# A change to a kernel

A Trainium2 kernel in Tile. Each change is traced through the code before it is run; then its result is given, and at the end why.

## The inputs

From the reference program:

~~~python
D_MODEL = 1024
BATCH = 1
SEQ = 512
DEPTH = 2
N_MIXERS = 2
N_GLA_LAYERS = (DEPTH + 1) // 2
N_SWA_LAYERS = DEPTH // 2
GLA_HEADS = 4
GLA_DK = D_MODEL // 2
GLA_DV = D_MODEL
GLA_HK = GLA_DK // GLA_HEADS
GLA_HV = GLA_DV // GLA_HEADS
GLA_GATE_RANK = 16
GLA_GATE_NORMALIZER = 16.0
GLA_CHUNK = 64
GLA_IN = 2 * GLA_DK + 2 * GLA_DV + GLA_GATE_RANK
SWA_HEAD_DIM = 64
SWA_Q_HEADS = D_MODEL // SWA_HEAD_DIM
SWA_GROUP = 8
SWA_KV_HEADS = SWA_Q_HEADS // SWA_GROUP
SWA_WINDOW = 128
SWA_BLOCK = SWA_WINDOW
SWA_IN = (SWA_Q_HEADS + 2 * SWA_KV_HEADS) * SWA_HEAD_DIM
D_FF = 4 * D_MODEL
NORM_EPS = 1e-6
POOL_WINDOWS = (2, 4, 8, 16)
POOL_GROUP = D_MODEL // 8
POOL_WIDTH = POOL_GROUP * len(POOL_WINDOWS)
SSM_D_INNER = D_MODEL
SSM_HEAD_DIM = 64
SSM_HEADS = SSM_D_INNER // SSM_HEAD_DIM
SSM_GROUPS = 2
SSM_STATE = 128
SSM_CONV = 4
SSM_CHUNK = 128
SSM_CONV_DIM = SSM_D_INNER + 2 * SSM_GROUPS * SSM_STATE
EVEN_IN = POOL_WIDTH + SSM_D_INNER + SSM_CONV_DIM + SSM_HEADS
def setup_inputs(seed=0):
    out = dict(first_inputs(seed))
    for name, value in second_inputs(seed + 1).items():
        if name != "x":
            out[name + "_2"] = value
    return out
def setup_inputs(seed=0):
    import zlib
    import numpy as np
    out = dict(_drawn_inputs(seed))
    spreads = {}
    factors = {'gla_b_gate_up': 8.0,
     'swa_sinks': 7.274,
     'pool_scale_2': 3.714,
     'conv_b_2': 8.0,
     'd_skip_2': 8.0,
     'ssm_norm_w_2': 4.522,
     'q_norm_w_2': 8.0,
     'kv_norm_w_2': 5.023,
     'fgate_b_2': 29.944}
    for name, (base, spread) in spreads.items():
        noise = np.random.default_rng([zlib.crc32(name.encode()), seed]).standard_normal(out[name].shape)
        drawn = base * np.exp(spread * noise) if base else spread * noise
        out[name] = __import__('jax').numpy.asarray(drawn.astype(out[name].dtype))
    for name, factor in factors.items():
        out[name] = (out[name] * factor).astype(out[name].dtype)
    return out
~~~

## The kernel

This version passes the check below. Parts that the changes do not touch are left out, as marked.

~~~python
import numpy as np
import concourse.bass as bass
import concourse.tile as tile
from concourse import mybir
F32 = mybir.dt.float32
BF16 = mybir.dt.bfloat16
F32R = mybir.dt.float32r
U32 = mybir.dt.uint32
AF = mybir.ActivationFunctionType
ALU = mybir.AluOpType
P, T, D, NT = 128, 512, 1024, 4
NEG = -1.0e30
ALPHA = 4.0 ** 0.25
GLA_IN, SWA_IN, EVEN_IN, ODD_IN, DFF, DFF2 = 3088, 1280, 3088, 2344, 4096, 2816
def _consts():
    parts, at = [], {}
# ... lines 17 to 19 left out
        at[name] = (sum(p.shape[1] for p in parts), a.shape[1])
        parts.append(b)
    i = np.arange(P)
    same = (i[:, None] // 64) == (i[None, :] // 64)
# ... lines 24 to 43 left out
VCOLS = {}
# ... lines 45 to 54 left out
def _cvec(x):
    out = np.zeros((P, NV), np.float32)
    def put(name, a):
        c0, k = VCOLS[name]
# ... lines 59 to 92 left out
WSHAPES = {"gla_w_in": (1, D, GLA_IN), "gla_w_out": (1, D, D), "swa_w_in": (1, D, SWA_IN), "swa_w_out": (1, D, D),
# ... lines 94 to 97 left out
class Weights:
# ... lines 99 to 107 left out
    def pack(self, x):
        out = {}
        for stream, specs in self.specs.items():
            flat = np.empty(self.size[stream], np.float32)
            o = 0
            for parts, l, rows, ku, w in specs:
                b = np.concatenate([np.asarray(x[s])[l][rows][:, c] for s, c in parts], 1)
# ... lines 115 to 117 left out
            out[stream] = flat
        return out
STREAMS = {"gla_in": ["gla_w_in"], "gla_out": ["gla_w_out"], "swa_in": ["swa_w_in"], "swa_out": ["swa_w_out"],
           "up0": ["mlp_w_up"], "up1": ["mlp_w_up"], "dn0": ["mlp_w_down"], "dn1": ["mlp_w_down"],
           "ev_in": ["even_w_in_2"], "ev_out": ["even_w_out_2"], "od_in": ["odd_w_in_2"], "uq": ["w_uq_2"],
           "ukv": ["w_ukv_2"], "od_out": ["odd_w_out_2"], "gu0": ["ffn_w_gate_2", "ffn_w_up_2"],
# ... lines 124 to 140 left out
class _Rows:
    def __init__(self, tiles):
        self.tiles = tiles
    def __getitem__(self, i):
        return self.tiles[i[1]][(i[0],) + tuple(i[2:])]
class Net:
    def __init__(self, tc, I, out, weights, stack):
        self.tc, self.nc, self.I, self.out, self.W = tc, tc.nc, I, out, weights
        pool = lambda name, bufs, **k: stack.enter_context(tc.tile_pool(name=name, bufs=bufs, **k))
        self.pw = pool("w", 1)
        self.ps = pool("ps", 4, space=bass.MemoryType.PSUM)
        self.pc = pool("c", 1)
        self.n = 0
        self.raws = ["raw", "raw", "wb", "wb"]
        nc = self.nc
        self.const = self.pc.tile([P, CONSTS.shape[1]], F32, name="const")
        self.cv = self.pc.tile([P, NV], F32, name="cv")
# ... lines 158 to 164 stand in the diff
        return self.const[:, o : o + n]
    def swm(self):
        o = CAT["upper"][0]
        return self.const[:, o : o + 1024].rearrange("p (a c) -> p a c", a=2)[:, :, :P]
    def cam(self, n):
        o = CAT["evm"][0]
        return self.const[:, o - n : o]
    def v(self, name, k):
        return self.cv[:, VCOLS[name][0] + k : VCOLS[name][0] + k + 1]
    def nm(self, s):
        self.n += 1
        return f"{s}_{self.n}"
# ... lines 177 to 183 stand in the diff
        return self.pw.tile([P, 512], dt, tag="w", name=self.nm("w"), bufs=12)
    def sm(self, n=16, bufs=12):
        return self.pw.tile([P, 16], F32, tag="sm", name=self.nm("sm"), bufs=bufs)[:, :n]
    def junk(self):
        return self.pw.tile([P, 512], BF16, tag="junk", name=self.nm("junk"), bufs=1)
    def small(self):
        b = self.pw.tile([P, 56], F32, tag="small", name=self.nm("small"), bufs=1)
        r = BROWS.index("small")
        self.nc.gpsimd.dma_start(b, self.I["bvec"][r : r + 1, :56].to_broadcast([P, 56]))
        return b
    def bcast(self, name):
        b = self.pw.tile([P, D], F32, tag="wb", name=self.nm("wb"), bufs=2)
        r = BROWS.index(name)
        self.nc.gpsimd.dma_start(b, self.I["bvec"][r : r + 1, :].to_broadcast([P, D]))
        return b
    def split(self, hi, lo, src, scale=None, bias=None):
        nc = self.nc
        if bias is not None:
            a = nc.scalar.activation(hi, src, AF.Identity, bias=bias)
            b = nc.vector.scalar_tensor_tensor(out=lo, in0=src, scalar=bias, in1=hi.bitcast(F32), op0=ALU.add, op1=ALU.subtract)
        elif scale is not None:
            a = nc.scalar.activation(hi, src, AF.Copy, scale=scale)
            b = nc.vector.scalar_tensor_tensor(out=lo, in0=src, scalar=scale, in1=hi.bitcast(F32), op0=ALU.mult, op1=ALU.subtract)
        else:
            a = nc.scalar.copy(hi, src)
            b = nc.vector.tensor_tensor(out=lo, in0=src, in1=hi.bitcast(F32), op=ALU.subtract)
        return a, b
    def mm(self, out, a, b, first, last):
        self.nc.tensor.matmul(out, a, b, start=first, stop=last)
    def mm3(self, out, ah, al, bh, bl, first, last):
        self.mm(out, ah, bh, first, False)
        self.mm(out, ah, bl, False, False)
        self.mm(out, al, bh, False, last)
    def spare(self):
        t = self.big().rearrange("p a c -> p (a c)")
        return [(t[:, 2048 * i : 2048 * i + 1024], t[:, 2048 * i + 1024 : 2048 * i + 2048]) for i in range(2)]
    def unit(self, stream, parts, l, ks, scale=None, rowmap=None, room=None):
        nc = self.nc
        rows = np.concatenate([np.arange(k * P, (k + 1) * P) for k in ks])
        if rowmap is not None:
            rows = rowmap[rows]
        ku = len(ks)
        off, w = self.W.block(stream, parts, l, rows, ku)
        n = ku * w
        tag = self.raws.pop(0) if self.raws else "raw"
        raw = self.pw.tile([P, 1024], F32, tag=tag, name=self.nm(tag), bufs=2)[:, :n]
        nc.sync.dma_start(raw, self.I["w_" + stream][off : off + P * n].rearrange("(p c) -> p c", p=P))
        if room is None:
            room = [self.pw.tile([P, 1024], F32R, tag=x, name=self.nm(x), bufs=4) for x in ("whi", "wlo")]
        h_, l_ = room
        f = lambda q, a, b: (h_[:, q * w + a : q * w + b], l_[:, q * w + a : q * w + b])
        if scale is None:
            self.split(h_[:, :n], l_[:, :n], raw)
        else:
            for q, k in enumerate(ks):
                self.split(*f(q, 0, w), raw[:, q * w : q * w + w], scale=None if scale is None else scale(k))
        return f
    def units(self, stream, parts, l, korder, scale=None, rowmap=None):
        w = sum(len(c) for _, c in parts)
        ku = 1
        while ku * 2 * w <= 1024 and ku * 2 <= len(korder):
            ku *= 2
# ... lines 246 to 259 stand in the diff
                tok = slice(256 * th, 256 * th + 256)
                for j in range(N):
                    r = self.bank("ga"[j % 2])[: ws[j], :256]
                    for ks, f in us:
                        for q, k in enumerate(ks):
                            self.mm3(r, *f(q, o[j], o[j + 1]), hi[:, k, tok], lo[:, k, tok], k == 0, k == K - 1)
                    evac(j, r, 256 * th, 256 * th + 256)
                    if j in (1, 2):
                        xT.trace(j + 2)
            return
        bs = [self.bank(tag) for _ in tiles]
        for ks, load in us:
            f = load()
            last = ks[-1] == K - 1
            for j, q in [(j, q) for j in range(N) for q in range(len(ks))] if last else [(j, q) for q in range(len(ks)) for j in range(N)]:
                k = ks[q]
                self.mm3(bs[j][: ws[j]], *f(q, o[j], o[j + 1]), hi[:, k], lo[:, k], k == 0, k == K - 1)
                if k == K - 1:
                    evac(j, bs[j][: ws[j]], 0, T)
    def mmt(self, out, act, w, first, last):
        (ah, al), (wh, wl) = act, w
        self.mm(out, ah, wh, first, False)
        self.mm(out, ah, wl, False, False)
        self.mm(out, al, wh, False, last)
    def gemm_b(self, stream, l, parts, xT, evac, scale=None, tokens=False, K=8, tag="g"):
        hi, lo = xT
        us = self.units(stream, parts, l, list(range(K)), scale)
        w = sum(len(c) for _, c in parts)
        def one(b, t, f, q, k):
            tok = slice(t * P, t * P + P)
            self.mmt(b[:, :w], (hi[:, k, tok], lo[:, k, tok]), f(q, 0, w), k == 0, k == K - 1)
            if k == K - 1:
                evac(t, b[:, :w])
        if tokens:
            us_, us = list(us), []
            for i, (ks, load) in enumerate(us_):
                if i % 2 == 0 and i < 4:
                    xT.trace(1 + i // 2)
                us.append((ks, load()))
            xT.rest()
            for t in range(NT):
                b = self.bank("g")
                for i, (ks, f) in enumerate(us):
                    if t > 0 and i == len(us) // 2:
                        xT.trace(t + 2)
                    for q, k in enumerate(ks):
                        one(b, t, f, q, k)
            return
        bs = [self.bank(tag) for _ in range(NT)]
        for ks, load in us:
            f = load()
            last = ks[-1] == K - 1
            for t, q in [(t, q) for t in range(NT) for q in range(len(ks))] if last else [(t, q) for q in range(len(ks)) for t in range(NT)]:
                one(bs[t], t, f, q, ks[q])
    def bias_rows(self, name):
        nc = self.nc
        b = self.pw.tile([P, D], F32R, tag="wb", name=self.nm("wb"), bufs=2)
# ... lines 317 to 325 left out
    def out_gemm(self, stream, src, l, K, act, bound, scale=None, rowmap=None, order1=None, bias=None):
        banks = {}
        for half in range(2):
            order = list(range(K)) if half == 0 or order1 is None else order1
            us = list(self.units(stream, [(src, np.arange(512) + 512 * half)], l, order, scale, rowmap))
# ... lines 331 to 345 left out
            rooms = self.spare() + self.spare() if half else [None]
# ... lines 347 to 355 left out
    def rstd(self, ss, n, eps, cols=1):
        r = self.sm(cols)
        self.nc.gpsimd.tensor_scalar(out=r, in0=ss, scalar1=1.0 / n, scalar2=eps, op0=ALU.mult, op1=ALU.add)
        r2 = self.sm(cols)
        self.nc.gpsimd.tensor_tensor(out=r2, in0=r, in1=self.half[:, :cols], op=ALU.pow)
        return r2
    def sumsq2(self, a, b, both=False):
        nc = self.nc
        ss = self.sm(2)
        for i, src in enumerate((a, b)):
            if both and i == 1:
                nc.vector.tensor_tensor_reduce(out=self.w(), in0=src, in1=src, scale=1.0, scalar=0.0, op0=ALU.mult, op1=ALU.add,
                                               accum_out=ss[:, 1:2])
# ... lines 369 to 373 left out
    def to_xT(self, t, halves, xT):
        nc = self.nc
        hi, lo = xT
        tok = slice(t * P, t * P + P)
        for h in range(2):
# ... lines 379 to 383 left out
            ks = slice(4 * h, 4 * h + 4)
            self.split(hi[:, ks, tok], lo[:, ks, tok], b.rearrange("p (k c) -> p k c", k=4))
    def pre(self, t, xT, norm, both=False):
# ... lines 387 to 407 left out
    def post_ln(self, t, pa, pb, g, b):
# ... lines 409 to 415 left out
        mv = self.sm(2)
# ... lines 417 to 429 left out
        xT = None if nxt == "end" else self.new_xT()
# ... lines 431 to 436 left out
        bound.xT = xT or XT(None, None)
        return bound, xT
    def start(self, norm):
        nc = self.nc
        xT = self.new_xT()
        load = lambda t: nc.sync.dma_start(self.x[t], self.I["x"][t * P : t * P + P, :])
# ... lines 443 to 455 left out
        xT.rest = rest
        return xT
    def ffn(self, xT, kind, l, post, nxt):
        nc = self.nc
        mlp = kind == "mlp"
        K = 32 if mlp else 22
        hs = [self.big(F32) for _ in range(-(-K // 8))]
        h = lambda k: hs[k // 8][:, k % 8]
        scale = (lambda k: self.v(f"mlppre{l}", k)) if mlp else None
        col = lambda n: np.arange(n * P, n * P + P)
        for g in range(8 if mlp else 11):
            if mlp:
                tiles = [("mlp_w_up", col(4 * g + j)) for j in range(4)]
                def evac(j, b, t0, t1):
# ... lines 470 to 472 left out
            else:
                tiles = [(s, col(2 * g + j)) for s in ("ffn_w_gate_2", "ffn_w_up_2") for j in range(2)]
                def evac(j, b, t0, t1):
# ... lines 476 to 482 left out
        src, stream = ("mlp_w_down", f"dn{l}") if mlp else ("ffn_w_down_2", f"fd{l}")
        bs = {(hf, t): self.bank("ga"[hf]) for hf in range(2) for t in range(NT)}
        def one(hf, t, k, ah, al, w):
            tok = slice(t * P, t * P + P)
            self.mmt(bs[hf, t], (ah[:, tok], al[:, tok]), w, k == 0, k == K - 1)
        late, rooms = [], []
        for i in range(K // 2):
            hl = []
            for k in (2 * i, 2 * i + 1):
                hh, ll = self.w(F32R), self.w(F32R)
                self.split(hh, ll, h(k))
                hl.append((hh, ll))
            for hf in range(2):
                if i >= K // 2 - 2 and not rooms:
                    rooms = self.spare()
# ... lines 498 to 512 left out
    def gla(self, xT, post, nxt):
        nc = self.nc
        scale = lambda k: self.v("mixpre0", k)
        src = "gla_w_in"
        ar = np.arange
# ... lines 518 to 521 left out
        oT = self.new_xT()
# ... lines 523 to 549 left out
        def ev_qk(names):
            def ev(j, b, t0, t1):
                kind, h = names[j]
                if kind == "q":
                    nc.vector.scalar_tensor_tensor(out=E[h], in0=b, scalar=float(128 ** -0.5), in1=E[h], op0=ALU.mult, op1=ALU.mult)
                else:
                    nc.vector.tensor_tensor(out=Ei[h], in0=b, in1=Ei[h], op=ALU.mult)
            return ev
        def qk(names):
            tiles = [(src, ar(P) + h * P + (0 if n == "q" else 512)) for n, h in names]
            self.gemm_a("gla_in", 0, tiles, xT, ev_qk(names), scale)
        def v_half(i, tokens=False):
            def ev(t, b):
                nc.scalar.copy(vv[:, t, 512 * i : 512 * i + 512], b)
            self.gemm_b("gla_in", 0, [(src, 1024 + 512 * i + ar(512))], xT, ev, scale, tokens=tokens)
        def g_half(i):
            def ev(t, b):
                nc.scalar.activation(gg[:, t, 512 * i : 512 * i + 512], b, AF.Silu)
            self.gemm_b("gla_in", 0, [(src, 2048 + 512 * i + ar(512))], xT, ev, scale)
        def head(h):
# ... lines 570 to 588 left out
            for n in range(7):
# ... lines 590 to 592 left out
                rows = slice(64 * (n % 2), 64 * (n % 2) + 64)
# ... lines 594 to 601 left out
            at = self.w()
# ... lines 603 to 605 left out
            ss = self.sm(4)
            obs = []
            for t in range(NT):
# ... lines 609 to 612 left out
                tok = slice(t * P, t * P + P)
                self.mm(r, at[:, tok], vv[:, t, hc], True, False)
                if t > 0:
                    self.mm(r, qz[0][:, tok], Sn(2 * t), False, False)
                self.mm(r, qz[1][:, tok], Sn(2 * t + 1), False, True)
                nc.scalar.activation(self.junk()[:, :256], r, AF.Square, accum_out=ss[:, t : t + 1])
            r_ = self.rstd(ss, 256, 1e-6, 4)
            on = []
            for t in range(NT):
                if t % 2 == 0:
                    on.append(self.w())
                c = slice((t % 2) * 256, (t % 2) * 256 + 256)
                nc.vector.scalar_tensor_tensor(out=on[-1][:, c], in0=obs[t // 2][:, c], scalar=r_[:, t : t + 1], in1=gg[:, t, hc], op0=ALU.mult, op1=ALU.mult)
            for j in range(2):
                b = self.bank("a")
                for t in range(NT):
                    c0 = (t % 2) * 256 + j * P
                    nc.tensor.transpose(b[:, t * P : t * P + P], on[t // 2][:, c0 : c0 + P], self.ident)
                self.split(oT[0][:, 2 * h + j], oT[1][:, 2 * h + j], b)
# ... lines 632 to 639 left out
        self.gemm_a("gla_in", 0, [(src, 3072 + ar(16))], xT, ev_glr, scale)
# ... lines 641 to 644 left out
        head(0)
        head(1)
        qk([("q", 2), ("k", 2), ("q", 3), ("k", 3)])
        v_half(1)
        g_half(1)
        head(2)
        head(3)
        bound, xT2 = self.bounder(post, nxt)
        act = lambda k, t: (oT[0][:, k, t * P : t * P + P], oT[1][:, k, t * P : t * P + P])
        self.out_gemm("gla_out", "gla_w_out", 0, 8, act, bound, scale=lambda k: self.v("gnorm", k % 2), order1=[6, 7, 0, 1, 2, 3, 4, 5])
        return xT2
    def swa(self, xT, post, nxt):
        nc = self.nc
        scale = lambda k: self.v("mixpre1", k)
        src = "swa_w_in"
        small = self.small()
# ... lines 661 to 667 stand in the diff
                n = names[j]
                if n == "k":
                    self.split(kh[:, t0:t1], kl[:, t0:t1], b, bias=self.v("swab", 8))
                elif n == "v":
                    vT = self.w()[:, : t1 - t0]
                    nc.scalar.activation(vT, b, AF.Identity, bias=self.v("swab", 9))
# ... lines 674 to 686 stand in the diff
                bk = self.bank("a")
                p = self.s()
                ps.append(p)
                k0 = max(b - 1, 0) * P
                nk = b * P + P - k0
                for hh in range(2):
                    rows = slice(64 * hh, 64 * hh + 64)
                    r = bk[:, 256 * hh : 256 * hh + nk]
                    pr = p[:, 256 * hh : 256 * hh + nk]
                    qs = slice(b * P, b * P + P)
                    self.mm3(r, qh[rows, j, qs], ql[rows, j, qs], kh[rows, k0 : k0 + nk], kl[rows, k0 : k0 + nk], True, True)
                    i = 2 * b + hh
                    m = self.swm() if b else self.c("causal")
                    v = (lambda a: a.rearrange("p (a c) -> p a c", a=2)) if b else (lambda a: a)
                    nc.vector.tensor_tensor_reduce(out=v(pr), in0=v(r), in1=m, scale=-0.125, scalar=nsink[:, 2 * j + hh : 2 * j + hh + 1],
                                                   op0=ALU.add, op1=ALU.min, accum_out=nm[:, i : i + 1])
                    nc.scalar.activation(pr, pr, AF.Exp, scale=-1.0, bias=nm[:, i : i + 1], accum_out=den[:, i : i + 1])
            def norm():
                es = self.sm(8)
                nc.vector.tensor_tensor(out=es.rearrange("p (b h) -> p b h", h=2), in0=nm.rearrange("p (b h) -> p b h", h=2),
# ... lines 707 to 710 left out
                for b in range(4):
                    for hh in range(2):
                        i = 2 * b + hh
                        pr = ps[b][:, 256 * hh : 256 * hh + (256 if b else P)]
                        nc.vector.tensor_scalar(out=pr, in0=pr, scalar1=den[:, i : i + 1], scalar2=None, op0=ALU.mult)
            return ps, [lambda b=b: block(b) for b in range(4)] + [norm]
        def values(j, ps):
            o, pT = [], {}
            def tr(kt):
                nq = 256 if kt < 3 else P
                bk = self.bank("a")
                for hh in range(2):
                    c0 = 256 * hh
                    nc.tensor.transpose(bk[:, c0 : c0 + P], ps[kt][:, c0 + (P if kt else 0) : c0 + (P if kt else 0) + P], self.ident)
                    if kt < 3:
                        nc.tensor.transpose(bk[:, c0 + P : c0 + 256], ps[kt + 1][:, c0 : c0 + P], self.ident)
                pth, ptl = self.w(F32R), self.w(F32R)
                v = lambda a: a.rearrange("p (a c) -> p a c", a=2)[:, :, :nq]
                self.split(v(pth), v(ptl), v(bk))
                pT[kt] = pth, ptl, nq
# ... lines 731 to 748 stand in the diff
        late = []
        def pair(j):
            nonlocal late
            if j < 8:
                ps, steps = scores(j)
# ... lines 754 to 760 stand in the diff
            if j < 6:
                proj([j + 2])
        bound, xT2 = self.bounder(post, nxt)
        act = lambda k, t: (oT[0][:, k, t * P : t * P + P], oT[1][:, k, t * P : t * P + P])
        self.out_gemm("swa_out", "swa_w_out", 0, 8, act, bound, rowmap=SWA_ROWS, order1=[7, 6, 0, 1, 2, 3, 4, 5], bias=bias)
        return xT2
    def even(self, xT, post, nxt):
        nc = self.nc
        src = "even_w_in_2"
        ar = np.arange
        small = self.small()
        tm = lambda a: a.rearrange("p a c -> p (a c)").rearrange("p (t c) -> p t c", t=NT)
        h8 = lambda a: a.rearrange("p (e c) -> p e c", c=64)
        b8 = lambda a: a.unsqueeze(2).to_broadcast([P, 8, 64])
        z, xs, ub = tm(self.big(F32)), None, None
        cst = self.w(F32R)
        identr, evmr, selr = cst[:, 0:128], cst[:, 128:256], self.selr[:64]
        nc.scalar.copy(identr, self.ident)
# ... lines 779 to 782 left out
        dt, da, nacs, eacs, dst, cd, t0_, t1_ = [sc[:, 64 * i : 64 * i + 64] for i in range(8)]
        Bm, Cm, Bt, cbT, prev = {}, {}, {}, {}, {}
        def z_half(i, tokens=False):
            def ev(t, b):
                nc.scalar.activation(z[:, t, 512 * i : 512 * i + 512], b, AF.Silu)
            self.gemm_b("ev_in", 0, [(src, 512 + 512 * i + ar(512))], xT, ev, tokens=tokens)
        def ev_dt(b):
            d = self.w()
            nc.scalar.activation(d[:16], b, AF.Identity, bias=self.v("dtb", 0)[:16])
            p = self.bank("a")
            for t in range(NT):
                nc.tensor.transpose(p[:, 16 * t : 16 * t + 16], d[:16, t * P : t * P + P], self.ident[:16, :16])
# ... lines 795 to 797 left out
            nc.scalar.activation(u, u, AF.Exp, scale=-1.0)
# ... lines 799 to 832 left out
        def ev(names):
            def f(j, b, t0, t1):
                nonlocal xs, ub
                n = names[j]
                if n == "dt":
                    ev_dt(b)
                elif n[0] == "B":
                    g = int(n[1])
                    Bm[g] = self.s()
                    conv(8 + g, b, Bm[g])
                    p = self.bank("a")
                    for t in range(NT):
                        nc.tensor.transpose(p[:, t * P : t * P + P], Bm[g][:, t * P : t * P + P], self.ident)
                    Bt[g] = self.s()
                    nc.scalar.copy(Bt[g], p)
                elif n[0] == "C":
                    g = int(n[1])
                    Cm[g] = self.s()
                    conv(10 + g, b, Cm[g])
                    p = self.bank("a")
                    for t in range(NT):
                        c = slice(t * P, t * P + P)
                        self.mm(p[:, c], Bm[g][:, c], Cm[g][:, c], True, True)
                    cbT[g] = self.w()
                    nc.scalar.copy(cbT[g], p)
                elif n[0] == "x":
                    i = int(n[1])
                    if xs is None:
                        xs = tm(self.big(F32))
                    y = self.w()
                    conv(i, b, y)
                    p = self.bank("a")
                    for t in range(NT):
                        nc.tensor.transpose(p[:, t * P : t * P + P], y[:, t * P : t * P + P], self.ident)
                    nc.scalar.copy(xs[:, :, i * P : i * P + P], p.rearrange("p (t c) -> p t c", t=NT))
                else:
                    if ub is None:
                        ub = self.big(F32)
                    nc.scalar.copy(ub[:, int(n[1])], b)
            return f
        def proj(names):
            base = {"u": 0, "x": 1536, "B": 2560, "C": 2816}
            cols = lambda n: 3072 + ar(16) if n == "dt" else base[n[0]] + P * int(n[1]) + ar(P)
            self.gemm_a("ev_in", 0, [(src, cols(n)) for n in names], xT, ev(names))
        def pools():
            pw = self.w()
# ... lines 879 to 897 left out
        def decays(t, g):
            tok = slice(t * P, t * P + P)
# ... lines 900 to 922 left out
        def chunk(t, g):
            tok = slice(t * P, t * P + P)
# ... lines 925 to 952 left out
        def normed(t):
            tok = slice(t * P, t * P + P)
# ... lines 955 to 957 left out
            for g in range(2):
# ... lines 959 to 963 left out
                ks = slice(4 * g, 4 * g + 4)
# ... lines 965 to 985 left out
        def act(k, t):
            tok = slice(t * P, t * P + P)
# ... lines 988 to 990 left out
    def odd(self, xT, post, nxt):
        nc = self.nc
        src = "odd_w_in_2"
        ar = np.arange
# ... lines 995 to 1000 left out
        ckn = [self.w() for _ in range(2)]
# ... lines 1002 to 1011 left out
        def ev_c(t, b):
            tok = slice(t * P, t * P + P)
# ... lines 1014 to 1016 left out
            ss = self.sm(1)
# ... lines 1018 to 1020 left out
        def fgate():
# ... lines 1022 to 1030 left out
            for r in (0, 64):
                nc.scalar.activation(NF[r : r + 8], p[:8], AF.Copy, scale=-8.0)
# ... lines 1033 to 1036 left out
        def flush():
            nonlocal late
            _weave(order, [], late)
            late = []
        def head(q, k, v, scale, out, row, decay=None):
            nonlocal late
            ps, nm, den = [], self.sm(4), self.sm(4)
            def block(b):
                n = b * P + P
                bk = self.bank("a")[:, :n]
                if decay is not None:
                    rr = slice(row, row + 64)
                    self.mm(bk, selr[rr, decay : decay + 1].to_broadcast([64, P]), NF[rr, :n], True, False)
                self.mm3(bk, *q(b), *k(n), decay is None, True)
                p = self.s()[:, :n]
                ps.append(p)
                nc.vector.tensor_tensor_reduce(out=p, in0=bk, in1=self.cam(n), scale=-scale, scalar=3.0e38, op0=ALU.add, op1=ALU.min,
                                               accum_out=nm[:, b : b + 1])
                nc.scalar.activation(p, p, AF.Exp, scale=-1.0, bias=nm[:, b : b + 1], accum_out=den[:, b : b + 1])
            def norm():
                nc.vector.reciprocal(den, den)
                for b in range(NT):
                    nc.vector.tensor_scalar(out=ps[b], in0=ps[b], scalar1=den[:, b : b + 1], scalar2=None, op0=ALU.mult)
            _weave(order, [lambda b=b: block(b) for b in range(NT)] + [norm], late)
            late = values(ps, v, out, row)
        def values(ps, v, out, row):
            m = 64 if row == 0 else P
            pT, o = {}, []
            def tr(kt):
                n = T - kt * P
                bk = self.bank("a")[:, :n]
                for b in range(kt, NT):
                    nc.tensor.transpose(bk[:, (b - kt) * P : (b - kt) * P + P], ps[b][:, kt * P : kt * P + P], self.ident)
                ph, pl = self.w(F32R)[:, :n], self.w(F32R)[:, :n]
                self.split(ph, pl, bk)
                pT[kt] = ph, pl
            def pv(kt):
                if kt == 0:
                    o.append(self.bank("a"))
                vh, vl = v(kt)
                self.mm3(o[0][:m, kt * P :], vh, vl, *pT[kt], kt == 0, kt == NT - 1)
# ... lines 1078 to 1173 stand in the diff
            tok = slice(t * P, t * P + P)
            o = oF if k < 4 else oM
            return o[:, k % 4, tok], o[:, 4 + k % 4, tok]
        self.out_gemm("od_out", "odd_w_out_2", 0, 8, act, bound, order1=[6, 7, 0, 1, 2, 3, 4, 5])
        return xT2
def _arrays(x):
    x = {k: np.asarray(v) for k, v in x.items()}
    return {"x": np.ascontiguousarray(x["x"].reshape(T, D)), "consts": CONSTS, "cvec": _cvec(x), "bvec": _bvec(x),
            "wg3": _wg3(x), "poolw": np.ascontiguousarray(x["pool_w_2"][0].transpose(1, 0, 2).reshape(P, 512))}, x
def _wsize(stream):
    n = 0
    for s in STREAMS[stream]:
        _, a, b = WSHAPES[s]
        n += a * b
    return n
def _program(net, parts):
    xT = net.start(parts[0] in ("gla", "mlp0", "swa", "mlp1"))
# ... lines 1191 to 1198 left out
    for i, p in enumerate(parts):
        n = "end" if i + 1 == len(parts) else "norm" if parts[i + 1] in ("mlp0", "swa", "mlp1") else "plain"
        xT = L[p](xT, n)
ALL = ["gla", "mlp0", "swa", "mlp1", "even", "ffn0", "odd", "ffn1"]
def kernel(**inputs):
# ... lines 1204 to 1208 left out
    I = {}
    for k, a in arrays.items():
        I[k] = nc.dram_tensor("in_" + k, a.shape, mybir.dt.from_np(a.dtype), kind="ExternalInput").ap()
    for st in STREAMS:
        I["w_" + st] = nc.dram_tensor("in_w_" + st, (_wsize(st),), F32, kind="ExternalInput").ap()
    out = nc.dram_tensor("out", (T, D), F32, kind="ExternalOutput").ap()
# ... lines 1215 to 1221 left out
~~~

## The check

Each version is built for the chip and then run in the instruction-level simulator with its race detector on. The run must end, and the outputs must be finite and agree with the reference within bounds. A version can fail by a data race, a semaphore race, a deadlock, NaN or inf, wrong values, a read of memory that it has not written, or a refusal by the build. The simulator fills memory that was never written with NaN and refuses most reads of bytes that still belong to an earlier tile. Tile gives a tile its slot at its first write; tiles of one tag take their slots in the order in which the code first writes them, while other ready work may be reordered; a deadlock over slots is found when the kernel is built.

## Change 1, to the kernel above

~~~diff
--- before.py
+++ after.py
@@ -158,7 +158,8 @@
         self.selr = self.pc.tile([P, 16], F32R, name="selr")
         self.half = self.pc.tile([P, 8], F32, name="half")
         nc.gpsimd.memset(self.half, -0.5)
-        self.x = [self.pc.tile([P, D], F32, name=f"x{t}") for t in range(NT)]
+        self.xs = tc.dram_tile([T, D], F32, name="xs")
+        self.x = self.new_x()
         self.ident = self.cv[:, VCOLS["ident"][0] : VCOLS["ident"][0] + P]
     def c(self, name):
         o, n = CAT[name]
@@ -177,7 +178,17 @@
     def bank(self, tag):
         return self.ps.tile([P, 512], F32, tag=tag, name=self.nm("ps" + tag), bufs=4)
     def big(self, dt=F32R):
-        return self.pw.tile([P, 8, T], dt, tag="T", name=self.nm("T"), bufs=6)
+        return self.pw.tile([P, 8, T], dt, tag="T", name=self.nm("T"), bufs=7)
+    def new_x(self):
+        x = self.big(F32).rearrange("p a c -> p (a c)")
+        return [x[:, D * t : D * t + D] for t in range(NT)]
+    def x_out(self):
+        for t in range(NT):
+            self.nc.sync.dma_start(self.xs[t * P : t * P + P, :], self.x[t])
+    def x_in(self):
+        self.x = self.new_x()
+        for t in range(NT):
+            self.nc.sync.dma_start(self.x[t], self.xs[t * P : t * P + P, :])
     def s(self, dt=F32):
         return self.pw.tile([P, 512], dt, tag="s", name=self.nm("s"), bufs=8)
     def w(self, dt=F32):
@@ -246,14 +257,14 @@
         for i in range(0, len(korder), ku):
             ks = korder[i : i + ku]
             yield ks, lambda room=None, ks=ks: self.unit(stream, parts, l, ks, scale, rowmap, room)
-    def gemm_a(self, stream, l, tiles, xT, evac, scale=None, halves=False, K=8, tag="g"):
+    def gemm_a(self, stream, l, tiles, xT, evac, scale=None, halves=False, K=8, tag="g", rooms=()):
         hi, lo = xT
         us = self.units(stream, tiles, l, list(range(K)), scale)
         ws = [len(c) for _, c in tiles]
         o = [int(v) for v in np.cumsum([0] + ws)]
         N = len(tiles)
         if halves:
-            us = [(ks, load()) for ks, load in us]
+            us = [(ks, load(*rooms[i : i + 1])) for i, (ks, load) in enumerate(us)]
             xT.trace(2)
             xT.rest()
             for th in range(2):
@@ -661,7 +672,11 @@
         nsink = self.sm()
         nc.vector.tensor_scalar(out=nsink, in0=small[:, 0:16], scalar1=-1.0, scalar2=None, op0=ALU.mult)
         qh, ql = self.big(), self.big()
-        kh, kl, vh, vl = [self.w(F32R) for _ in range(4)]
+        kh, kl = self.w(F32R), self.w(F32R)
+        rooms = [None, None] + self.spare()
+        vz = [self.pw.tile([P, 1024], F32R, tag=x, name=self.nm(x), bufs=4) for x in ("whi", "wlo")]
+        for v in vz:
+            nc.gpsimd.memset(v.bitcast(F32), 0.0)
         oT = self.new_xT()
         def ev(names):
             def f(j, b, t0, t1):
@@ -674,13 +689,15 @@
                     p = self.bank("a")[:, : t1 - t0]
                     for c in range(0, t1 - t0, P):
                         nc.tensor.transpose(p[:, c : c + P], vT[:, c : c + P], self.ident)
-                    self.split(vh[:, t0:t1], vl[:, t0:t1], p)
+                    for hh in range(2):
+                        own = lambda a: a.rearrange("p (b c) -> p b c", c=P)[:, :, 64 * hh : 64 * hh + 64]
+                        self.split(*[own(v[:, 512 * hh + t0 : 512 * hh + t1]) for v in vz], own(p))
                 else:
                     self.split(qh[:, n, t0:t1], ql[:, n, t0:t1], b, bias=self.v("swab", n))
             return f
-        def proj(names, halves=False):
+        def proj(names, halves=False, rooms=()):
             cols = lambda n: SWA_K if n == "k" else SWA_V if n == "v" else SWA_Q[n]
-            self.gemm_a("swa_in", 0, [(src, cols(n)) for n in names], xT, ev(names), scale, halves=halves)
+            self.gemm_a("swa_in", 0, [(src, cols(n)) for n in names], xT, ev(names), scale, halves=halves, rooms=rooms)
         def scores(j):
             ps, nm, den = [], self.sm(8), self.sm(8)
             def block(b):
@@ -731,18 +748,14 @@
             def pv(kt):
                 pth, ptl, nq = pT[kt]
                 if kt == 0:
-                    o.extend(self.bank("a") for _ in range(2))
-                ks = slice(kt * P, kt * P + P)
+                    o.append(self.bank("a"))
                 for hh in range(2):
-                    r = o[hh][:, kt * P : kt * P + nq]
+                    r = o[0][:, kt * P : kt * P + nq]
+                    v = [a[:, 512 * hh + kt * P : 512 * hh + kt * P + P] for a in vz]
                     c = slice(256 * hh, 256 * hh + nq)
-                    self.mm(r, vh[:, ks], pth[:, c], kt == 0, False)
-                    self.mm(r, vh[:, ks], ptl[:, c], False, False)
-                    self.mm(r, vl[:, ks], pth[:, c], False, kt == 3)
+                    self.mm3(r, *v, pth[:, c], ptl[:, c], kt == hh == 0, kt == 3 and hh == 1)
             def end():
-                for hh in range(2):
-                    rows = slice(64 * hh, 64 * hh + 64)
-                    self.split(oT[0][rows, j], oT[1][rows, j], o[hh][rows])
+                self.split(oT[0][:, j], oT[1][:, j], o[0])
             return [lambda kt=kt: tr(kt) for kt in range(4)] + [lambda kt=kt: pv(kt) for kt in range(4)] + [end]
         S, T_, V = (lambda i: ("s", i)), (lambda i: ("v", i)), (lambda i: ("v", 4 + i))
         order = [S(0), T_(0), S(1), T_(2), V(0), S(2), T_(1), V(2), S(3), T_(3), V(1), V(3), ("v", 8), S(4)]
@@ -754,7 +767,7 @@
             _weave(order, steps if j < 8 else [], late)
             if j < 8:
                 late = values(j, ps)
-        proj(["k", "v", 0, 1], halves=True)
+        proj(["k", "v", 0, 1], halves=True, rooms=rooms)
         bias = self.bias_rows("swabo")
         for j in range(9):
             pair(j)
@@ -1078,96 +1091,126 @@
             end = lambda: self.split(out[0], out[1], o[0][row : row + 64])
             return [lambda kt=kt: tr(kt) for kt in range(NT)] + [lambda kt=kt: pv(kt) for kt in range(NT)] + [end]
         self.gemm_b("od_in", 0, [(src, np.concatenate([2056 + ar(288), 1536 + ar(8)]))], xT, ev_c, tokens=True)
+        self.x_out()
         fgate()
-        fv = self.big()
-        self.gemm_b("od_in", 0, [(src, 1024 + ar(512))], xT, lambda t, b: self.split(fv[:, t], fv[:, 4 + t], b))
-        oF = None
-        def fox_qk(g):
-            d = self.big()
-            names = [(x, 2 * g + i) for i in range(2) for x in (0, 1)]
-            def ev(j, b, t0, t1):
-                at = 4 * (j % 2) + j // 2
-                self.split(d[:, at, t0:t1], d[:, at + 2, t0:t1], b)
-            self.gemm_a("od_in", 0, [(src, 512 * x + P * i + ar(P)) for x, i in names], xT, ev)
-            return d
-        def fox(g, d):
-            for h in range(4 * g, 4 * g + 4):
-                r = 64 * (h % 2)
-                rows, i = slice(r, r + 64), h // 2
-                j = i % 2
-                vc = slice(64 * h, 64 * h + 64) if r == 0 else slice(P * i, P * i + P)
-                head(lambda b, rows=rows, j=j: (d[rows, j, b * P : b * P + P], d[rows, 2 + j, b * P : b * P + P]),
-                     lambda n, rows=rows, j=j: (d[rows, 4 + j, :n], d[rows, 6 + j, :n]),
-                     lambda t, vc=vc: (fv[:, t, vc], fv[:, 4 + t, vc]), 0.125, (oF[rows, i], oF[rows, 4 + i]), r, decay=h)
-        d0 = fox_qk(0)
-        oF = self.big()
-        fox(0, d0)
-        d1 = fox_qk(1)
-        cqs = []
-        def ev_cq(t, b):
-            ss = self.sm(1)
-            nc.scalar.activation(self.junk(), b, AF.Square, accum_out=ss)
-            r = self.rstd(ss, 512, 1e-6)
-            c = self.w()
-            nc.vector.tensor_scalar(out=c, in0=b, scalar1=r, scalar2=None, op0=ALU.mult)
-            cqs.append(c)
-        self.gemm_b("od_in", 0, [(src, 1544 + ar(512))], xT, ev_cq)
-        fox(1, d1)
-        flush()
-        cq = self.big()
-        for t in range(NT):
+        ds, fv, oF, oM = {}, None, None, None
+        def fox_qk(i):
+            if i % 2 == 0:
+                ds[i // 2] = self.big()
+            d, j = ds[i // 2], i % 2
+            def ev(x, b, t0, t1):
+                self.split(d[:, 4 * x + j, t0:t1], d[:, 4 * x + j + 2, t0:t1], b)
+            self.gemm_a("od_in", 0, [(src, 512 * x + P * i + ar(P)) for x in (0, 1)], xT, ev)
+        def fox(h):
+            nonlocal oF
+            if h == 0:
+                oF = self.big()
+            r, i = 64 * (h % 2), h // 2
+            d, rows, j = ds[i // 2], slice(r, r + 64), i % 2
+            vc = slice(64 * h, 64 * h + 64) if r == 0 else slice(P * i, P * i + P)
+            head(lambda b: (d[rows, j, b * P : b * P + P], d[rows, 2 + j, b * P : b * P + P]),
+                 lambda n: (d[rows, 4 + j, :n], d[rows, 6 + j, :n]),
+                 lambda t: (fv[:, t, vc], fv[:, 4 + t, vc]), 0.125, (oF[rows, i], oF[rows, 4 + i]), r, decay=h)
+        def fox_v():
+            nonlocal fv
+            fv = self.big()
+            self.gemm_b("od_in", 0, [(src, 1024 + ar(512))], xT, lambda t, b: self.split(fv[:, t], fv[:, 4 + t], b))
+        cqs, cq, ck, mv = None, None, None, None
+        def low_rank():
+            nonlocal cqs
+            cqs = self.big(F32)
+            def ev(t, b):
+                ss = self.sm(1)
+                nc.scalar.activation(self.junk(), b, AF.Square, accum_out=ss)
+                r = self.rstd(ss, 512, 1e-6)
+                nc.vector.tensor_scalar(out=cqs[:, t], in0=b, scalar1=r, scalar2=None, op0=ALU.mult)
+            self.gemm_b("od_in", 0, [(src, 1544 + ar(512))], xT, ev)
+        def low_rank_T():
+            nonlocal cq, ck
+            cq = self.big()
+            for t in range(NT):
+                p = self.bank("g")
+                for k in range(4):
+                    nc.tensor.transpose(p[:, k * P : k * P + P], cqs[:, t, k * P : k * P + P], self.ident)
+                tok = slice(t * P, t * P + P)
+                self.split(cq[:, 0:4, tok], cq[:, 4:8, tok], p.rearrange("p (k c) -> p k c", k=4))
+            ck = [self.w(F32R) for _ in range(4)]
+            for t in range(NT):
+                tok = slice(t * P, t * P + P)
+                p = self.bank("g")
+                for k in range(2):
+                    c0 = 256 * (t % 2) + k * P
+                    nc.tensor.transpose(p[:, k * P : k * P + P], ckn[t // 2][:, c0 : c0 + P], self.ident)
+                for k in range(2):
+                    self.split(ck[k][:, tok], ck[2 + k][:, tok], p[:, k * P : k * P + P])
+        kvn, qn = (lambda k: self.v("kvn", k)), (lambda k: self.v("qn", k))
+        ckT = lambda: (_Rows(ck[:2]), _Rows(ck[2:]))
+        def mla_v():
+            nonlocal mv
+            mv = self.big()
+            vcols = np.concatenate([128 * h + 64 + ar(64) for h in range(8)])
+            self.gemm_b("ukv", 0, [("w_ukv_2", vcols)], ckT(), lambda t, b: self.split(mv[:, t], mv[:, 4 + t], b), scale=kvn, K=2)
+        ms = {}
+        def heads_T(gr, at, y, t):
             p = self.bank("g")
-            for k in range(4):
-                nc.tensor.transpose(p[:, k * P : k * P + P], cqs[t][:, k * P : k * P + P], self.ident)
+            for i in range(4):
+                nc.tensor.transpose(p[:96, i * P : i * P + P], y[:, 96 * i : 96 * i + 96], self.ident)
             tok = slice(t * P, t * P + P)
-            self.split(cq[:, 0:4, tok], cq[:, 4:8, tok], p.rearrange("p (k c) -> p k c", k=4))
-        ck = [self.w(F32R) for _ in range(4)]
-        for t in range(NT):
-            tok = slice(t * P, t * P + P)
-            p = self.bank("g")
-            for k in range(2):
-                c0 = 256 * (t % 2) + k * P
-                nc.tensor.transpose(p[:, k * P : k * P + P], ckn[t // 2][:, c0 : c0 + P], self.ident)
-            for k in range(2):
-                self.split(ck[k][:, tok], ck[2 + k][:, tok], p[:, k * P : k * P + P])
-        mv = self.big()
-        oM = self.big()
-        ckT = lambda K: (_Rows(ck[:2]), _Rows(ck[2:]))
-        cqT = (cq[:, 0:4], cq[:, 4:8])
-        kvn, qn = (lambda k: self.v("kvn", k)), (lambda k: self.v("qn", k))
-        for gr in range(2):
-            q_, k_ = self.big(), self.big()
-            def heads_T(dst, y, t):
-                p = self.bank("g")
-                for i in range(4):
-                    nc.tensor.transpose(p[:96, i * P : i * P + P], y[:, 96 * i : 96 * i + 96], self.ident)
-                tok = slice(t * P, t * P + P)
-                self.split(dst[:96, 0:4, tok], dst[:96, 4:8, tok], p[:96].rearrange("p (k c) -> p k c", k=4))
+            for i in range(2):
+                m = ms[2 * gr + i]
+                self.split(m[:96, at : at + 2, tok], m[:96, at + 2 : at + 4, tok], p[:96, 256 * i : 256 * i + 256].rearrange("p (k c) -> p k c", k=2))
+        def mla_qk(gr):
             def ev_k(t, b):
                 y = self.w()
                 y3 = y[:, :384].rearrange("p (n c) -> p n c", n=4)
                 nc.scalar.copy(y3[:, :, :64], b.rearrange("p (n c) -> p n c", n=4))
                 nc.scalar.copy(y3[:, :, 64:], kr[:, t].unsqueeze(1).to_broadcast([P, 4, 32]))
-                heads_T(k_, y, t)
+                heads_T(gr, 4, y, t)
             def ev_q(t, b):
                 y = self.w()
                 nc.scalar.copy(y[:, :384], b)
                 rope(y[:, :384].rearrange("p (n c) -> p n c", n=4)[:, :, 64:], y[:, 384:], t, 4)
-                heads_T(q_, y, t)
+                heads_T(gr, 0, y, t)
+            for i in range(2):
+                ms[2 * gr + i] = self.big()
             kcols = np.concatenate([128 * h + ar(64) for h in range(4 * gr, 4 * gr + 4)])
-            self.gemm_b("ukv", 0, [("w_ukv_2", kcols)], ckT(2), ev_k, scale=kvn, K=2)
-            self.gemm_b("uq", 0, [("w_uq_2", 384 * gr + ar(384))], cqT, ev_q, scale=qn, K=4)
-            if gr == 0:
-                vcols = np.concatenate([128 * h + 64 + ar(64) for h in range(8)])
-                self.gemm_b("ukv", 0, [("w_ukv_2", vcols)], ckT(2), lambda t, b: self.split(mv[:, t], mv[:, 4 + t], b), scale=kvn, K=2)
-            for i in range(4):
-                h = 4 * gr + i
-                r = 64 * (h % 2)
-                rows, j = slice(r, r + 64), h // 2
-                vc = slice(64 * h, 64 * h + 64) if r == 0 else slice(P * j, P * j + P)
-                head(lambda b: (q_[:96, i, b * P : b * P + P], q_[:96, 4 + i, b * P : b * P + P]),
-                     lambda n: (k_[:96, i, :n], k_[:96, 4 + i, :n]),
-                     lambda t, vc=vc: (mv[:, t, vc], mv[:, 4 + t, vc]), float(96 ** -0.5), (oM[rows, j], oM[rows, 4 + j]), r)
+            self.gemm_b("ukv", 0, [("w_ukv_2", kcols)], ckT(), ev_k, scale=kvn, K=2)
+            self.gemm_b("uq", 0, [("w_uq_2", 384 * gr + ar(384))], (cq[:, 0:4], cq[:, 4:8]), ev_q, scale=qn, K=4)
+        def mla(h):
+            nonlocal oM
+            if h == 0:
+                oM = self.big()
+            r, j, i = 64 * (h % 2), h // 2, h % 2
+            m, rows = ms[j], slice(r, r + 64)
+            vc = slice(64 * h, 64 * h + 64) if r == 0 else slice(P * j, P * j + P)
+            head(lambda b: (m[:96, i, b * P : b * P + P], m[:96, 2 + i, b * P : b * P + P]),
+                 lambda n: (m[:96, 4 + i, :n], m[:96, 6 + i, :n]),
+                 lambda t: (mv[:, t, vc], mv[:, 4 + t, vc]), float(96 ** -0.5), (oM[rows, j], oM[rows, 4 + j]), r)
+        fox_qk(0)
+        fox(0)
+        fox_v()
+        fox(1)
+        fox_qk(1)
+        fox(2)
+        fox_qk(2)
+        fox(3)
+        fox_qk(3)
+        fox(4)
+        low_rank()
+        fox(5)
+        low_rank_T()
+        fox(6)
+        mla_v()
+        mla_qk(0)
+        fox(7)
+        mla(0)
+        mla(1)
+        mla_qk(1)
+        for h in range(2, 6):
+            mla(h)
+        self.x_in()
+        mla(6)
+        mla(7)
         flush()
         bound, xT2 = self.bounder(post, nxt)
         def act(k, t):
~~~

### Trace

1. Hunks in order.
- `__init__`: x leaves pool "c" for a tile of tag "T"; a DRAM tile `xs` is added.
- `big`: 6 to 7 bufs; `new_x`, `x_out`, `x_in` are new.
- `gemm_a`: `rooms`, used only under `halves`.
- `swa` set-up: vh/vl (tag "w") become `vz`, one whi and one wlo tile, zeroed; one spare T tile.
- `ev` "v", `pv`, `end`: zero-padded V, one "a" bank in place of two.
- `odd`: x is spilled and reloaded, qk goes per head pair, `cqs` goes to T, `ms` tiles replace `q_`/`k_`, and heads interleave with projections.

2. Space. x was 4 tiles of 1024 x 4 = 16,384 bytes per partition. One T tile is 8 x 512 x 4 = 16,384. T gains one, "c" loses as much: zero growth. `vz` takes existing whi/wlo slots.

3. x views. `x[:, D*t : D*t+D]` for t=0..3 covers 0..4095 of 4096. `self.pw` and `self.n` exist before `new_x` is called. The first write is the load in `start`. In every layer but odd, x holds one T slot throughout, and the seventh buffer pays for it. For example mlp: four `hs` + two xT + x = 7. `out_gemm` in `gla` or `swa`: two sources + two xT2 + two spares + x = 7.

4. `rooms`. For k, v, 0, 1 the width is 512, so ku=2 and there are four units of n=1024. `load(*rooms[i:i+1])` gives None, None, pair 0, pair 1; each pair holds 1024-wide hi and lo views, within 4096. With `rooms=()` the slice is empty and `load()` runs as before.
whi then holds vz + units 0 and 1 = 3 of 4, so all four units can live together. Later `proj([j+2])` has width 128, one unit, and 3 free slots. `vz` is last read in the final `pv`, traced before `out_gemm` asks for its weights.

5. T in swa. Is an eighth slot needed? Live at the first projection: x, xT (2), spare, qh, ql = 6. oT is first written by `end` of values(0), traced in pair(1), after the projection's matmuls were the spare's last readers. Then x 1 + xT 2 + qh, ql 2 + oT 2 = 7. It fits exactly.

6. Padded V. `nc.gpsimd.memset(v.bitcast(F32), 0.0)` writes SBUF, legal for GpSimd, all 1024 columns. `own` on a 256-wide half gives [P, 2, 64] on both sides; hh=0 fills columns 0-63 of each key block in 0..511, hh=1 columns 64-127 of each block in 512..1023. The other halves stay zero, so nothing is unwritten. Zero has the same bits however it is rounded for F32R. The F32R `NF` already feeds 64-row matmuls while `NF[r : r + 8]` fills 8 rows, its other lines being left out.

7. PSUM accumulation. `kt == hh == 0` is true only for the first of eight triples. kt=0,hh=0 starts over columns 0..255 and clears the bank's bits; kt=0,hh=1 adds there. By `order` kt=2 comes next: it covers 256..511, meets clear bits and overwrites, then hh=1 adds. kt=1 covers 128..383, all set by then, so it adds. kt=3 covers 384..511, already set by kt=2, so it adds. The Trainium skill's PSUM page gives exactly this: a matmul without the first flag adds where set and overwrites where clear. There is one start in the bank, so no second group clears it.
Rows 0-63 receive hh=0 plus zeros, 64-127 hh=1 plus zeros. `split(oT[0][:, j], oT[1][:, j], o[0])` stores both halves where the old code put them.

8. odd, spill. All of the previous bound's deferred work is traced by the end of the `tokens=True` gemm (`xT.trace`), before `x_out`. The stores read the finished x; x_in reads `xs` later through a tracked DRAM tile. A DMA that reads what an earlier DMA on the same queue wrote is not ordered after it by the queue, but Tile's dependency gives a completion wait. All that x_out waits on precedes it, so the sync queue cannot be held by something behind it.

9. fox indices. `fox_qk(i)` loads columns 128i and 512+128i: q at j and j+2, k at 4+j and 6+j of `ds[i//2]`. fox(h) reads `ds[h//4]` with j=(h//2)%2, the same places. h=2 follows qk(1), h=4 qk(2), h=6 qk(3). fox(0) precedes `fox_v`, so is fv None when read? `lambda t: (fv[:, t, vc], ...)` is called only by pv(0) of the late values, woven in fox(1), after `fv` is bound. `d`, `rows`, `vc` are locals of each call.

10. T in odd, by first write. After x_out: xT 2, ds0 = 3; fv 4; oF (end of fox 0, in fox 1) 5; ds1 6; cqs 7 at most, ds0 having been last read by fox(3). After low_rank xT is free. cq, mv follow. At mla_qk(0): oF, fv, ds1, cq, mv, ms0, ms1 = 7 (cqs is done in low_rank_T). fox(7) scores end ds1; its values, woven in mla(0), end fv. oM is written in mla(1): oF, cq, mv, ms0, ms1, oM = 6.
Is mla_qk(1) then eight? Its ms2, ms3 join, but ms0 was last read by the scores of mla(1), traced before. So oF, oM, cq, mv, ms1, ms2, ms3 = 7. At x_in cq and ms1 are dead: oF, oM, mv, ms2 at most, ms3, x = 6. The end: oF, oM, x, xT2, two spares = 7. The left-out set-up (995-1011) could own a T tile; none is printed.

11. mla indices. heads_T puts heads 2i, 2i+1 of the group (columns 256i..256i+255) into `ms[2*gr+i]`, q at 0-1 and 2-3, k at 4-5 and 6-7. mla(h) reads `ms[h//2]` with i=h%2 at i, 2+i, 4+i, 6+i. Agreed; only rows :96 are written or read.

12. Other tags. "w": cqs frees four; ck adds four only after that and ckn dies in low_rank_T. Late values are not traced inside projections, so their pT tiles come later. "s": one late head keeps four of eight, and the next takes four; the projections' printed lines take none.

13. Forecast. No fault was found on the printed lines. The riskiest access is the first write of ms2/ms3 at exactly seven live T tiles, closed by mla(1) being the last reader of `ms[0]` before `mla_qk(1)`. What remains is the builder's view of the zeroed F32R tile and of `tc.dram_tile`, and a possible unseen T tile in odd. A pass is expected.

Verdict before the run: it passes the check (chance of passing: 80 in 100).

### Result

The version passed the check.

## Why change 1 passed

A near version deadlocked:

~~~text
DeadlockException: Deadlock detected!
Tile wb_2918_17806 (needed by I-17807, InstDMACopy from kernel.py::197) is waiting for a slot of tag 'wb' of pool 'w' (bufs=2); all of that tag's slots are held by wb_2681_15935, wb_2682_15937.
Tile T_2496_15197 (needed by I-15226, InstTensorCopy from kernel.py::208) is waiting for a slot of tag 'T' of pool 'w' (bufs=6); all of that tag's slots are held by T_2145_13598, T_2346_14547, T_2382_14692, T_2414_14822, T_2448_15035, T_2495_15196.
[cut]
~~~

From that version to this one:

~~~diff
--- before.py
+++ after.py
@@ -159,5 +159,6 @@
         self.half = self.pc.tile([P, 8], F32, name="half")
         nc.gpsimd.memset(self.half, -0.5)
-        self.x = [self.pc.tile([P, D], F32, name=f"x{t}") for t in range(NT)]
+        self.xs = tc.dram_tile([T, D], F32, name="xs")
+        self.x = self.new_x()
         self.ident = self.cv[:, VCOLS["ident"][0] : VCOLS["ident"][0] + P]
     def c(self, name):
@@ -178,5 +179,15 @@
         return self.ps.tile([P, 512], F32, tag=tag, name=self.nm("ps" + tag), bufs=4)
     def big(self, dt=F32R):
-        return self.pw.tile([P, 8, T], dt, tag="T", name=self.nm("T"), bufs=6)
+        return self.pw.tile([P, 8, T], dt, tag="T", name=self.nm("T"), bufs=7)
+    def new_x(self):
+        x = self.big(F32).rearrange("p a c -> p (a c)")
+        return [x[:, D * t : D * t + D] for t in range(NT)]
+    def x_out(self):
+        for t in range(NT):
+            self.nc.sync.dma_start(self.xs[t * P : t * P + P, :], self.x[t])
+    def x_in(self):
+        self.x = self.new_x()
+        for t in range(NT):
+            self.nc.sync.dma_start(self.x[t], self.xs[t * P : t * P + P, :])
     def s(self, dt=F32):
         return self.pw.tile([P, 512], dt, tag="s", name=self.nm("s"), bufs=8)
@@ -1081,4 +1092,5 @@
             return [lambda kt=kt: tr(kt) for kt in range(NT)] + [lambda kt=kt: pv(kt) for kt in range(NT)] + [end]
         self.gemm_b("od_in", 0, [(src, np.concatenate([2056 + ar(288), 1536 + ar(8)]))], xT, ev_c, tokens=True)
+        self.x_out()
         fgate()
         ds, fv, oF, oM = {}, None, None, None
@@ -1190,11 +1202,14 @@
         fox(6)
         mla_v()
+        mla_qk(0)
         fox(7)
-        mla_qk(0)
         mla(0)
         mla(1)
         mla_qk(1)
-        for h in range(2, 8):
+        for h in range(2, 6):
             mla(h)
+        self.x_in()
+        mla(6)
+        mla(7)
         flush()
         bound, xT2 = self.bounder(post, nxt)
~~~

The deciding place is `mla_qk(1)` in `odd`; other places also reach seven in the passing version. When `ms[3]` is first written, seven T tiles are needed: `oF`, `cq`, `mv`, `ms[1]`, `oM`, `ms[2]` and `ms[3]`. The passing version has `bufs=7`, and `self.x_out()` ends the last use of x's T slot until `self.x_in()`, which follows the scores of `mla(5)`. All seven slots therefore serve the heads.

The near version has `bufs=6` and x outside the tag. Its message leaves T_2496 waiting while six tiles hold every slot. The message gives no variable names. Counting `nm` calls, with `rope` (left out) taking none, likely makes T_2495 and T_2496 `ms[2]` and `ms[3]`, and the other holders `oF` T_2145, `cq` T_2346, `mv` T_2382, `ms[1]` T_2414 and `oM` T_2448. None of those five can be released before readers traced later have run, and those are likely stuck behind the waiting write: `cq` is still wanted by the q projection of that `mla_qk(1)`, `ms[1]` by `mla(2)`, and the others later. The `wb` wait is likely a consequence, as its holders come 185 and 186 names after T_2496.

The deciding rule is the tag's slot count, from the code and the message. `bufs=7` without `x_out` would leave x as an eighth claimant (not run).

On a chip. No chip run of this version is shown, and a pass in the simulator leaves that open.

The trace in hindsight. The forecast was right. Step 10 decided it: it counts "oF, oM, cq, mv, ms1, ms2, ms3 = 7" at `mla_qk(1)`, one more than the six slots of the near version, and likely the same six holders plus the waiter. Recounted, steps 2, 4, 5 and 10 hold: 16,384 bytes, 3 of 4 whi slots, 7 in `swa`, 7 at `mla_qk(0)`. Step 9 has one slip: the `fv` lambda is not called only by `pv(0)`, since `vh, vl = v(kt)` stands outside `if kt == 0` and every `pv(kt)` calls it; all four calls for head 0 are woven in `fox(1)`, after `fv` is bound, so its conclusion stands. Step 3's "In every layer but odd" and the doubt over a T tile in `odd`'s set-up rest on left-out lines. The pass settles for the simulator the zeroed F32R tile, `tc.dram_tile` and that unseen T tile.

To carry over. When a change moves a long-lived buffer into a shared tag or reorders projections and heads, count the live tiles of that tag at each first write against `bufs`, including the spill and reload points.
